# A change to a kernel

A Trainium2 kernel in raw Bass. Each change is traced through the code before it is run; then its result is given, and at the end why.

## The inputs

From the reference program:

~~~python
D_MODEL = 2048
BATCH = 1
SEQ = 256
DEPTH = 1
DEC_BATCH = 8
DEC_SEQ = 8
PAST_LEN = 256
PAGE_SIZE = 128
GLA_HEADS = 4
GLA_DK = 128
GLA_DV = 256
GLA_KW = GLA_HEADS * GLA_DK
GLA_VW = GLA_HEADS * GLA_DV
GLA_RANK = 16
GLA_TAU = 16.0
GLA_CHUNK = 64
FOX_HEADS = 8
FOX_DH = 128
FOX_W = FOX_HEADS * FOX_DH
FOX_BLOCK = 128
D_FF = ((8 * D_MODEL + 3 * 256 - 1) // (3 * 256)) * 256
EPS = 1e-6
IN_SPLITS = (GLA_KW, GLA_KW, GLA_VW, GLA_VW, GLA_RANK, FOX_W, FOX_W, FOX_W, FOX_HEADS, D_MODEL, D_MODEL)
D_IN = 2 * GLA_KW + 2 * GLA_VW + GLA_RANK + 3 * FOX_W + FOX_HEADS + 2 * D_MODEL
kernel_name = 'gla_fox_parallel_hybrid_step'
_drawn_inputs = setup_inputs
def setup_inputs(seed: int = 0) -> dict:
    key = jax.random.key(seed)
    ks = jax.random.split(key, 24)
    f32 = jnp.float32
    n_pages = PAST_LEN // PAGE_SIZE
    n_pool = (DEC_BATCH * n_pages * 5) // 4
    nrm = lambda k, shape, scale: jax.random.normal(k, shape, f32) * scale
    gain = lambda k, shape: 1.0 + 0.02 * jax.random.normal(k, shape, f32)
    page_table = jax.random.permutation(ks[6], n_pool)[: DEC_BATCH * n_pages].reshape(DEC_BATCH, n_pages).astype(jnp.int32)
    return {
        'x_prompt': nrm(ks[0], (BATCH, SEQ, D_MODEL), 1.0),
        'x_sample': nrm(ks[1], (DEC_BATCH, DEC_SEQ, D_MODEL), 1.0),
        'cache_k': nrm(ks[2], (DEPTH, n_pool, PAGE_SIZE, FOX_HEADS, FOX_DH), 1.0),
        'cache_v': nrm(ks[3], (DEPTH, n_pool, PAGE_SIZE, FOX_HEADS, FOX_DH), 1.0),
        'cache_lf': jax.nn.log_sigmoid(2.0 + jax.random.normal(ks[4], (DEPTH, n_pool, PAGE_SIZE, FOX_HEADS), f32)),
        'state_gla': nrm(ks[5], (DEPTH, DEC_BATCH, GLA_HEADS, GLA_DK, GLA_DV), 0.5),
        'page_table': page_table,
        'g_attn': gain(ks[7], (DEPTH, D_MODEL)),
        'w_in': nrm(ks[8], (DEPTH, D_MODEL, D_IN), D_MODEL ** -0.5),
        'w_gla_a2': nrm(ks[9], (DEPTH, GLA_RANK, GLA_KW), GLA_RANK ** -0.5),
        'b_gla_a': nrm(ks[10], (DEPTH, GLA_KW), 0.1),
        'b_fox_f': 2.0 + nrm(ks[11], (DEPTH, FOX_HEADS), 0.1),
        'g_gla_norm': gain(ks[12], (DEPTH, GLA_VW)),
        'w_pa': nrm(ks[13], (DEPTH, GLA_VW, D_MODEL), GLA_VW ** -0.5),
        'w_pb': nrm(ks[14], (DEPTH, FOX_W, D_MODEL), FOX_W ** -0.5),
        'w_o': nrm(ks[15], (DEPTH, D_MODEL, D_MODEL), D_MODEL ** -0.5),
        'g_ffn': gain(ks[16], (DEPTH, D_MODEL)),
        'w_gate': nrm(ks[17], (DEPTH, D_MODEL, D_FF), D_MODEL ** -0.5),
        'w_up': nrm(ks[18], (DEPTH, D_MODEL, D_FF), D_MODEL ** -0.5),
        'w_down': nrm(ks[19], (DEPTH, D_FF, D_MODEL), D_FF ** -0.5),
        'g_final': gain(ks[20], (D_MODEL,)),
    }
def setup_inputs(seed=0):
    import zlib
    import numpy as np
    out = dict(_drawn_inputs(seed))
    spreads = {}
    factors = {'g_gla_norm': 8.0, 'g_ffn': 4.158, 'g_final': 8.266, 'cache_lf': 3.441}
    for name, (base, spread) in spreads.items():
        noise = np.random.default_rng([zlib.crc32(name.encode()), seed]).standard_normal(out[name].shape)
        drawn = base * np.exp(spread * noise) if base else spread * noise
        out[name] = __import__('jax').numpy.asarray(drawn.astype(out[name].dtype))
    for name, factor in factors.items():
        out[name] = (out[name] * factor).astype(out[name].dtype)
    return out
~~~

## The kernel

This version passes the check below. Parts that the changes do not touch are left out, as marked.

~~~python
from contextlib import ExitStack
import numpy as np
import concourse.bass as bass
from concourse import mybir
F32 = mybir.dt.float32
F32R = mybir.dt.float32r
I32 = mybir.dt.int32
I8 = mybir.dt.int8
ALU = mybir.AluOpType
ACT = mybir.ActivationFunctionType
AX = mybir.AxisListType.X
ds = bass.ds
P = 128
EPS = 1e-6
NEVER = -3.0e38
SLOTS = 4
LEAD = 2
UNIT = 8
D, SEQ, NB, NT = 2048, 256, 8, 8
SAMPLE = NB * NT
T = SEQ + SAMPLE
GH, DK, DV = 4, 128, 256
FH, DH = 8, 128
PAGE, PAGES, POOL = 128, 2, 20
RANK = 16
KT = D // P
VT = DV // P
CH = 64
# ... lines 29 to 44 left out
TURNS, JOBS = GH, 20
TURN_UNITS = 2 * JOBS
U_PROJECT = 2
# ... lines 48 to 52 left out
J_PROJECT = 1
J_MERGE = J_PROJECT + TURNS * JOBS
# ... lines 55 to 57 left out
V0, V1, Q, K, R0, R1, FOX, GATES = 0, 1, 2, 3, 4, 5, 6, 12
G_ATTN, G_FFN, G_FINAL, G_GLA, B_GLA, B_FOX = 0, KT, 2 * KT, 3 * KT, 3 * KT + GH * VT, 3 * KT + GH * VT + GH
FOX_AT = (21, 31)
SIGNALS = """
weights_landed_0 weights_landed_1 weights_landed_2 weights_landed_3 pages_landed gains_landed a2_landed lf_past_landed
x_landed_0 x_landed_1 x_landed_2 x_landed_3 x_landed_4 x_landed_5 x_landed_6 x_landed_7
# ... lines 64 to 70 stand in the diff
gla_sum_spread gla_mean_ready gla_rstd_rough gla_out_ready gla_high_ready gla_low_ready
fox_rows_ready fox_qk_done fox_v_turned fox_logits_done fox_scores_ready fox_max_ready fox_tok_copies fox_exp_ready
fox_rows_done fox_probs_ready fox_max_s_ready fox_probs_turned fox_probs_t_ready fox_exp_s_ready fox_probs_s_ready
# ... lines 74 to 85 left out
def hybrid_step(nc, xT, cache_kT, cache_v, cache_lf, state_gla, page_table, gains_in, w_gla_a2, w_narrow, w_project,
                w_merge, w_out, w_gate_up, w_down_a, w_down_b, yT, state_prompt, state_sample, kT, vT, lfT):
    with ExitStack() as ctx:
# ... lines 89 to 91 left out
        high = sb("weights_high", [P, SLOTS, UNIT * P], F32R)
        low = sb("weights_low", [P, SLOTS, UNIT * P], F32R)
        a_high = sb("a_high", [P, KT, T], F32R)
        a_low = sb("a_low", [P, KT, T], F32R)
        b_high = sb("b_high", [P, KT, T], F32R)
        b_low = sb("b_low", [P, KT, T], F32R)
        gates = sb("gates", [P, 2 * KT, T])
        fox_qkv = sb("fox_qkv", [P, 2, 3, T])
        rstd_x = sb("rstd_x", [P, T])
        aux = sb("aux", [P, T])
        area = sb("area", [P, 6656])
# ... lines 103 to 106 left out
        def part(at, *shape, rows=P, start=0):
            n = 1
            for s in shape:
                n *= s
            v = area[start:start + rows, at:at + n]
            if len(shape) == 2:
                v = v.rearrange("p (a b) -> p a b", a=shape[0])
            return v
        x_raw = gates[:, 0:KT, :]
        decay_all = gates[:, 24:28, :]
        gla_v = gates[0:CH, 28:32, :].rearrange("p a b -> p (a b)").rearrange("p (c v) -> p c v", c=NC + 1)
        squares_x = gates[:, 16:20, :].rearrange("p (c a) b -> p c (a b)", c=2)
# ... lines 119 to 124 stand in the diff
        k_end = part(0, NC, DK, rows=CH)
        k_end_late = part(512, NB // 2, DK, rows=CH)
        states = part(1024, NC, DV)
        states_s = part(2048, NB, DV)
        decay = part(4096, T)
        q_dec = part(4416, T)
        k_inv = part(4736, T)
        k_end_f = part(5056, T)
        e_r = part(4736, VT, T)
        v_f = part(5376, VT, T)
        k_end_early = part(5376, NB // 2, DK, rows=CH)
        squares = part(5376, VT, T)
        o_gla = part(5376, VT, T)
        silu_r = part(6016, VT, T)
        keys = part(0, NB * PAGES, DH)
        values = part(2048, NB * PAGES, DH)
        v_tok = part(4096, 3, DH)
        probs = part(4864, 3 * P)
        probs_t = part(5248, 3, P)
        probs_s = part(5632, SAMPLE * 5, rows=SAMPLE)
# ... lines 145 to 151 stand in the diff
        square = part(0, T)
        sum_sq = part(320, T)
        rstd = part(640, T)
        rtmp = part(960, T)
        mean = part(1280, T)
        gate_s = part(1600, T)
        silu_g = part(1920, T)
        up_s = part(2240, T)
        hidden = part(2560, T)
        ident = sb("ident", [P, P])
        ones = sb("ones", [P, P])
        later = sb("later", [P, P])
# ... lines 164 to 169 left out
        pages = sb("pages", [1, NB * PAGES], I32)
        suffix = sb("suffix", [P, NB, PAGES, FH])
        c_tok = sb("c_tok", [P, 3, FH])
        stat = sb("stat", [P, 16])
        psum = ctx.enter_context(nc.psum_tensor("banks", [P, 8, 512], F32))
        def bank(b, a=0, n=512, rows=P):
            return psum[0:rows, b, a:a + n]
        def bank3(b, a, m, n, rows=P):
            return psum[0:rows, b, a:a + m * n].rearrange("p (m n) -> p m n", m=m)
        on = {name: ctx.enter_context(nc.semaphore(name)) for name in SIGNALS}
        landed = [on[f"weights_landed_{s}"] for s in range(SLOTS)]
        block = ctx.enter_context(nc.Block())
        @block.sync
        def _(sp):
            def load(u, source):
# ... lines 185 to 210 stand in the diff
                                     ).then_inc(on["states_landed"], 16)
                    for j, at in enumerate((22, 28)):
                        if at <= s < at + 2:
                            if s == at and j == 0:
                                sp.wait_ge(on["gla_inter_done"], i + 1)
                                sp.wait_ge(on["state_prompt_stored"], 16 * (i + 1))
# ... lines 217 to 223 stand in the diff
                            if s == at and j == 0:
                                sp.wait_ge(on["state_sample_stored"], 16 * (i + 1))
# ... lines 226 to 232 stand in the diff
                if s == 27:
                    sp.wait_ge(on["merged_ready"], 4)
                    sp.dma_start(gates[:, 4:8, :], xT[:, 0:4, :]).then_inc(on["x_back_0"], 16)
                if s == 31:
                    sp.wait_ge(on["merged_ready"], 8)
                    sp.dma_start(gates[:, 12:16, :], xT[:, 4:8, :]).then_inc(on["x_back_1"], 16)
            for s in range(2 * KT):
                load(U_OUT + s, w_out[s])
                if s == 3:
                    sp.wait_ge(on["merged_ready"], 12)
                    sp.dma_start(gates[:, 20:24, :], xT[:, 8:12, :]).then_inc(on["x_back_2"], 16)
                if s == 7:
                    sp.wait_ge(on["merged_ready"], 16)
                    sp.dma_start(gates[:, 28:32, :], xT[:, 12:16, :]).then_inc(on["x_back_3"], 16)
            for c in range(CHUNKS):
                for s in range(4 * CT):
                    load(U_FFN + U_CHUNK * c + s, w_gate_up[4 * CT * c + s])
                for m in range(KT):
                    load(U_FFN + U_CHUNK * c + 4 * CT + 2 * m, w_down_a[KT * c + m])
                    load(U_FFN + U_CHUNK * c + 4 * CT + 2 * m + 1, w_down_b[KT * c + m])
            for g in range(0, 4, 2):
                sp.wait_ge(on[f"y_ready_{g}"], 1)
                sp.dma_start(yT[:, 4 * g:4 * g + 4, :], gates[:, 8 * g + 4:8 * g + 8, :]).then_inc(on["y_stored"], 16)
            sp.wait_ge(on["y_stored"], 64)
        @block.gpsimd
        def _(pool):
            steps = [0]
            def link(instruction):
                steps[0] += 1
                instruction.then_inc(on["pool_steps"], 1)
                pool.wait_ge(on["pool_steps"], steps[0])
            pool.memset(ones[:, :], 1.0).then_inc(on["ones_ready"], 1)
# ... lines 265 to 273 stand in the diff
            pool.wait_ge(on["ones_ready"], 1)
            link(pool.affine_select(out=later[:, :], in_=ones[:, :], compare_op=ALU.is_gt, fill=0.0, base=0,
                                    pattern=[[-1, P]], channel_multiplier=1))
            link(pool.memset(keep_gla[:, :, :], 1.0))
            link(pool.affine_select(out=keep_gla[:, :, :], in_=keep_gla[:, :, :], compare_op=ALU.is_ge,
                                    fill=0.0, base=0, pattern=[[0, NC + 1], [1, CH]], channel_multiplier=-1))
            for base, pattern, mult in ((0, [[-NT, NB], [0, NT]], 1), (NT - 1, [[NT, NB], [0, NT]], -1)):
# ... lines 281 to 283 left out
            for base, pattern, mult in ((0, [[-NT, NB]], 1), (NT - 1, [[NT, NB]], -1)):
# ... lines 285 to 287 left out
            link(pool.affine_select(out=minus_head[:, :], in_=minus_head[:, :], compare_op=ALU.not_equal,
                                    fill=-1.0, base=-64, pattern=[[-1, FH]], channel_multiplier=1))
# ... lines 290 to 293 left out
            for base, pattern, mult in ((0, [[-NT, NB], [0, NT]], 1), (NT - 1, [[NT, NB], [0, NT]], -1),
                                        (0, [[-1, SAMPLE]], 1)):
# ... lines 296 to 301 stand in the diff
            pool.wait_ge(on["state_prompt_stored"], 16 * TURNS)
            pool.wait_ge(on["state_sample_stored"], 16 * TURNS)
# ... lines 304 to 306 left out
        def _(act):
            steps = [0]
            def link(instruction):
                steps[0] += 1
                instruction.then_inc(on["scalar_steps"], 1)
                act.wait_ge(on["scalar_steps"], steps[0])
            def prepare(u):
                if u >= UNITS:
                    return
                act.wait_ge(landed[u % SLOTS], 16 * (u // SLOTS + 1))
                if u >= SLOTS:
                    act.wait_ge(on["units_multiplied"], u - SLOTS + 1)
                n = tiles_of(u) * P
                act.activation(high[:, u % SLOTS, 0:n], raw[:, u % SLOTS, 0:n], ACT.Copy).then_inc(on["high_ready"], 1)
            def softplus(e, z, name):
                link(act.activation(e, z, ACT.Abs))
# ... lines 323 to 343 stand in the diff
                    act.activation(k_end_f, k_end_f, ACT.Exp, scale=1.0 / 16).then_inc(on["decay_ready"], 1)
                if s == 10:
                    act.wait_ge(on["gla_turned"], i + 1)
                    act.wait_ge(on["lf_stored"], 16)
                    act.activation(gla_v[:, 0:2, :], bank3(2, 0, 2, DV, CH), ACT.Copy).then_inc(on["gla_v_ready"], 1)
                    act.activation(gla_v[:, 2:4, :], bank3(3, 0, 2, DV, CH), ACT.Copy).then_inc(on["gla_v_ready"], 1)
                    act.activation(gla_v[:, 4, :], bank(4, 0, DV, CH), ACT.Copy).then_inc(on["gla_v_ready"], 1)
                    act.activation(k_end, bank3(5, 0, 4, DK, CH), ACT.Copy).then_inc(on["gla_v_ready"], 1)
# ... lines 352 to 366 left out
                if s == 18:
                    act.wait_ge(on["gla_mean_ready"], i + 1)
                    link(act.activation(decay, k_end_f, ACT.Ln))
                    act.activation(decay, decay, ACT.Exp, scale=-0.5).then_inc(on["gla_rstd_rough"], 1)
# ... lines 371 to 373 left out
            def fox(i, j, step):
                head = 2 * i + j
                if step == -4:
                    act.wait_ge(on["jobs_read"], J_PROJECT + JOBS * i + FOX + 3 * j + 2)
                    act.dma_start(kT[head], fox_qkv[:, j, 1, :]).then_inc(on[f"kv_stored_{j}"], 16)
                if step == -2:
                    act.wait_ge(on["jobs_read"], J_PROJECT + JOBS * i + FOX + 3 * j + 3)
# ... lines 381 to 409 left out
            def sigmoid(g, half, read):
                act.wait_ge(on["jobs_read"], read)
                tiles = gates[:, 8 * g + 4 * half:8 * g + 4 * half + 4, :]
                act.activation(tiles, tiles, ACT.Sigmoid).then_inc(on["sig_ready"], 1)
            def merged_high(m):
                act.wait_ge(on["merged_ready"], m + 1)
                act.activation(a_high[:, m, :], gates[:, tile_a(m), :], ACT.Copy).then_inc(on["merged_high_ready"], 1)
            def scaled_high(m):
# ... lines 418 to 420 left out
                act.activation(square, gates[:, tile_a(m), :], ACT.Square).then_inc(on["square_ready"], 1)
            def y_feature(m):
                act.wait_ge(on["resid_final"], m + 1)
                act.activation(square, gates[:, tile_a(m), :], ACT.Square).then_inc(on["y_square_ready"], 1)
                act.activation(gates[:, tile_b(m), :], gates[:, tile_a(m), :], ACT.Copy,
# ... lines 426 to 429 left out
            prepare(0)
            act.wait_ge(on["gains_landed"], 16)
            for c in range(8):
                act.wait_ge(on[f"x_landed_{c}"], 16)
                for k in (2 * c, 2 * c + 1):
                    act.activation(a_high[:, k, :], x_raw[:, k, :], ACT.Copy, scale=gains[:, G_ATTN + k:G_ATTN + k + 1]
                                   ).then_inc(on["x_high_ready"], 1)
                if c >= 2:
# ... lines 438 to 447 stand in the diff
                    if s == 0 and i > 0:
                        fox(i - 1, 1, 9)
                    if i == 0:
                        first_turn(s)
# ... lines 452 to 454 left out
            for s in range(2 * KT):
                prepare(U_MERGE + s + LEAD)
                if s == 0:
                    fox(TURNS - 1, 1, 9)
                if s < 4:
                    sigmoid(s, 0, J_PROJECT + TURNS * JOBS - 4)
# ... lines 461 to 470 left out
            for c in range(CHUNKS):
                final = c == CHUNKS - 1
                for s in range(U_CHUNK):
# ... lines 474 to 483 left out
                    if 4 <= s <= 4 * CT and s % 4 == 0:
                        f = s // 4 - 1
                        act.wait_ge(on["hidden_ready"], c * CT + f + 1)
                        act.activation(a_high[:, f, :], hidden, ACT.Copy).then_inc(on["hidden_high_ready"], 1)
# ... lines 488 to 493 left out
            for g in range(1, 4, 2):
                act.wait_ge(on[f"y_ready_{g}"], 1)
                act.dma_start(yT[:, 4 * g:4 * g + 4, :], gates[:, 8 * g + 4:8 * g + 8, :]).then_inc(on["y_stored"], 16)
        @block.vector
        def _(dve):
            steps = [0]
            def link(instruction):
                steps[0] += 1
                instruction.then_inc(on["vector_steps"], 1)
                dve.wait_ge(on["vector_steps"], steps[0])
            def prepare(u):
                if u >= UNITS:
                    return
                dve.wait_ge(on["high_ready"], u + 1)
                n = tiles_of(u) * P
                dve.tensor_tensor(low[:, u % SLOTS, 0:n], raw[:, u % SLOTS, 0:n], high[:, u % SLOTS, 0:n].bitcast(F32),
                                  ALU.subtract).then_inc(on["low_ready"], 1)
# ... lines 511 to 515 left out
            def log_sigmoid(z, e):
                return dve.scalar_tensor_tensor(out=z, in0=z, scalar=0.0, in1=e, op0=ALU.min, op1=ALU.subtract)
            def job_read(i, k):
                dve.wait_ge(on["units_multiplied"], U_PROJECT + TURN_UNITS * i + 2 * k + 2)
                out = bank((J_PROJECT + JOBS * i + k) % 2, 0, T)
# ... lines 521 to 527 stand in the diff
                elif k in (R0, R1):
                    link(dve.tensor_tensor(silu_r[:, k - R0, :], out, rstd_x[:, :], ALU.mult))
                    dve.sem_inc(on["r_ready"], 1)
                    dve.sem_inc(on["jobs_read"], 1)
                    return
                elif k < GATES:
# ... lines 534 to 536 left out
                    if n == 0:
                        last = dve.scalar_tensor_tensor(out=fox_qkv[:, j, n, :], in0=out, scalar=DH ** -0.5, in1=rstd_x[:, :],
                                                        op0=ALU.mult, op1=ALU.mult)
                    else:
                        last = dve.tensor_tensor(fox_qkv[:, j, n, :], out, rstd_x[:, :], ALU.mult)
                else:
# ... lines 543 to 563 stand in the diff
                        if h in (0, 3):
                            last.then_inc(on["z_all_ready"], 1)
                    dve.wait_ge(on["e_row_ready"], 1)
                    link(dve.scalar_tensor_tensor(out=lf_rows, in0=z_row, scalar=0.0, in1=e_row, op0=ALU.min, op1=ALU.subtract))
# ... lines 568 to 589 stand in the diff
                                                in1=bank(at, (b % 2) * DV, DV), op0=ALU.mult, op1=ALU.add)
            def silu(i, j):
                dve.wait_ge(on["swish_exp_ready"], 2 * i + j + 1)
                e = e_r[:, j, :]
                link(dve.tensor_scalar(e, e, 1.0, None, ALU.add))
# ... lines 595 to 601 stand in the diff
                    for a, n, t in ((0, NC, CH), (SEQ, NB, NT)):
                        bv = b[:, a:a + n * t].rearrange("p (c t) -> p c t", t=t)
# ... lines 604 to 612 stand in the diff
                    dve.wait_ge(on["gla_v_ready"], i * 4 + 4)
                    for b0, out in ((0, k_end_early), (NB // 2, k_end_late)):
                        dve.tensor_tensor(out, bank(4, DV, DK, CH).unsqueeze(1).to_broadcast([CH, NB // 2, DK]),
                                          own_rows[:, b0:b0 + NB // 2].unsqueeze(2).to_broadcast([CH, NB // 2, DK]), ALU.mult)
                    dve.copy_predicated(attn_gla[:, :, :], keep_gla[:, :, :], bank3(6, 0, NC + 1, CH, CH)
                                        ).then_inc(on["gla_attn_ready"], 1)
                if s == 13:
                    dve.wait_ge(on["gla_states_done"], i + 1)
                    link(dve.tensor_copy(states[:, 0, :], bank(2, 0, DV)))
                    for c in range(1, NC):
                        end = c * CH + CH - 1
                        link(dve.scalar_tensor_tensor(out=states[:, c, :], in0=states[:, c - 1, :], scalar=decay[:, end:end + 1],
# ... lines 625 to 645 left out
                if s == 19:
                    dve.wait_ge(on["gla_rstd_rough"], i + 1)
                    refine(decay, k_end_f, k_inv)
                    for j in range(VT):
                        last = dve.tensor_tensor(o_gla[:, j, :], bank(7 - j, 0, T), decay, ALU.mult)
                    link(last)
                    for j in range(VT):
                        last = dve.scalar_tensor_tensor(out=o_gla[:, j, :], in0=o_gla[:, j, :],
# ... lines 654 to 705 left out
            def gate_a_read(m):
                dve.wait_ge(on["sig_ready"], m // 4 + 1)
                dve.wait_ge(on["units_multiplied"], U_MERGE + m + 1)
                a = gates[:, tile_a(m), :]
                dve.tensor_tensor(a, bank((J_MERGE + m) % 2, 0, T), a, ALU.mult).then_inc(on["jobs_read"], 1)
            def gate_b_read(m):
                dve.wait_ge(on["sig_ready"], 4 + m // 4 + 1)
                dve.wait_ge(on["units_multiplied"], U_MERGE + KT + m + 1)
                a, b = gates[:, tile_a(m), :], gates[:, tile_b(m), :]
                link(dve.tensor_tensor(b, bank((J_MERGE + KT + m) % 2, 0, T), b, ALU.mult))
                dve.sem_inc(on["jobs_read"], 1)
# ... lines 717 to 722 left out
            def out_read(m):
                dve.wait_ge(on[f"x_back_{m // 4}"], 16)
                dve.wait_ge(on["units_multiplied"], U_OUT + 2 * m + 2)
                a, b = gates[:, tile_a(m), :], gates[:, tile_b(m), :]
                link(dve.tensor_tensor(a, bank((J_OUT + m) % 2, 0, T), b, ALU.add))
                dve.sem_inc(on["jobs_read"], 1)
# ... lines 729 to 740 left out
            def down_read(c, m, final):
                dve.wait_ge(on["units_multiplied"], U_FFN + U_CHUNK * c + 4 * CT + 2 * m + 2)
                a = gates[:, tile_a(m), :]
                link(dve.tensor_tensor(a, bank((J_FFN + J_CHUNK * c + 2 * CT + m) % 2, 0, T), a, ALU.add))
                dve.sem_inc(on["jobs_read"], 1)
# ... lines 746 to 752 left out
            prepare(0)
            dve.wait_ge(on["gains_landed"], 16)
            for c in range(8):
                for k in (2 * c, 2 * c + 1):
                    dve.wait_ge(on["x_high_ready"], k + 1)
                    dve.scalar_tensor_tensor(out=a_low[:, k, :], in0=x_raw[:, k, :], scalar=gains[:, G_ATTN + k:G_ATTN + k + 1],
                                             in1=a_high[:, k, :].bitcast(F32), op0=ALU.mult, op1=ALU.subtract
                                             ).then_inc(on["x_low_ready"], 1)
                dve.wait_ge(on["x_squared"], c + 1)
                if c == 1:
                    link(dve.tensor_tensor(sum_x, squares_x[:, 0, :], squares_x[:, 1, :], ALU.add))
                    dve.sem_inc(on["x_summed"], 1)
# ... lines 765 to 783 stand in the diff
                        fox(i, j, s - at)
            for s in range(2 * KT):
                prepare(U_MERGE + s + LEAD)
# ... lines 787 to 806 left out
            for c in range(CHUNKS):
                final = c == CHUNKS - 1
                for s in range(U_CHUNK):
# ... lines 810 to 823 left out
                    if s < 4 * CT and s % 4 == 2:
                        f = s // 4
                        dve.wait_ge(on["units_multiplied"], U_FFN + U_CHUNK * c + 4 * f + 2)
                        link(dve.tensor_tensor(gate_s, bank((J_FFN + J_CHUNK * c + 2 * f) % 2, 0, T), rstd, ALU.mult))
                        dve.sem_inc(on["jobs_read"], 1)
                        dve.sem_inc(on["gate_ready"], 1)
                    if 4 <= s <= 4 * CT and s % 4 == 0:
                        f = s // 4 - 1
                        dve.wait_ge(on["units_multiplied"], U_FFN + U_CHUNK * c + 4 * f + 4)
                        link(dve.tensor_tensor(up_s, bank((J_FFN + J_CHUNK * c + 2 * f + 1) % 2, 0, T), rstd, ALU.mult))
                        dve.sem_inc(on["jobs_read"], 1)
# ... lines 835 to 857 left out
        def _(pe):
            def multiply(u, k0, x_high, x_low, b, first, last, ready=None, between=None):
                pe.wait_ge(on["low_ready"], u + 1)
                tiles = tiles_of(u)
                for n in range(tiles):
                    k = k0 + n
                    if ready:
                        ready(k)
                    w_high = high[:, u % SLOTS, n * P:(n + 1) * P]
                    w_low = low[:, u % SLOTS, n * P:(n + 1) * P]
                    pe.matmul(bank(b, 0, T), w_high, x_high[:, k, :], start=first and n == 0, stop=False, skip_group_check=True)
                    pe.matmul(bank(b, 0, T), w_high, x_low[:, k, :], start=False, stop=False, skip_group_check=True)
                    done = pe.matmul(bank(b, 0, T), w_low, x_high[:, k, :], start=False, stop=last and n == tiles - 1,
                                     skip_group_check=True)
                    if n == tiles - 1:
                        done.then_inc(on["units_multiplied"], 1)
                    if between:
                        between(n)
            def turn(out, in_, rows, at=0):
                return pe.transpose(out, in_, ident[at:at + rows, at:at + rows])
# ... lines 878 to 890 stand in the diff
                    pe.matmul(bank(2 + h, 0, T), w_a2[:, h * DK:(h + 1) * DK], ga1, start=True, stop=True
                              ).then_inc(on["a2_multiplied"], 1)
                if s == 6 and n == 0:
                    pe.wait_ge(on["ident_ready"], 1)
                    pe.wait_ge(on["c_rows_ready"], 1)
                    for k in range(3):
# ... lines 897 to 907 stand in the diff
                    if n == 0:
                        pe.wait_ge(on["ident_ready"], 1)
                        pe.wait_ge(on["jobs_read"], J_PROJECT + JOBS * i + K + 1)
                        pe.wait_ge(on["fox_out_read"], 2 * i)
                    cols = slice(n * CH, (n + 1) * CH)
                    pe.matmul(bank(6, n * CH, CH, CH), k_inv[:, cols], q_dec[:, cols], start=True, stop=True)
                    for j in range(VT):
                        turn(bank(2 + n // 2, (n % 2) * DV + j * P, P, CH), v_f[:, j, cols], P)
                    last = turn(bank(5, n * DK, DK, CH) if n < NC else bank(4, DV, DK, CH), k_end_f[:, cols], P)
# ... lines 917 to 959 left out
                if s == 17 and n == 4:
                    pe.wait_ge(on["gla_sum_ready"], i + 1)
                    pe.matmul(bank(5, 0, T), ones[:, :], k_inv, start=True, stop=True).then_inc(on["gla_sum_spread"], 1)
# ... lines 963 to 969 left out
            def fox(i, j, step, n):
                q, k, v = (fox_qkv[:, j, t, :] for t in range(3))
                head = 2 * i + j
                if step == -1:
                    if n == 0:
                        pe.wait_ge(on["jobs_read"], J_PROJECT + JOBS * i + FOX + 3 * j + 1)
                        pe.wait_ge(on["keys_landed"], 16 * NB * PAGES * (head + 1))
# ... lines 977 to 981 left out
                if step == 0:
# ... lines 983 to 985 left out
                    if n == 0:
                        pe.wait_ge(on["jobs_read"], J_PROJECT + JOBS * i + FOX + 3 * j + 3)
# ... lines 988 to 1048 left out
                if step == 7:
                    if n == 0:
                        pe.wait_ge(on["fox_probs_st_ready"], 2 * head + 2)
                        pe.wait_ge(on["values_landed"], 16 * NB * PAGES * (head + 1))
                        add(bank(3, SEQ, SAMPLE), v_tok[0:SAMPLE, 2, :], probs_st[0:SAMPLE, 2, :], start=True)
# ... lines 1054 to 1058 left out
            def project_between(i, s, n):
                if i == 0:
                    first_turn(s, n)
# ... lines 1062 to 1073 stand in the diff
                        pe.wait_ge(on["jobs_read"], job - 1)
                    multiply(u, (s % 2) * UNIT, a_high, a_low, job % 2, s % 2 == 0, s % 2 == 1,
                             between=lambda n: project_between(i, s, n))
            def fox_ready(k):
                if k == KT - 1:
                    pe.wait_ge(on["fox_out_read"], FH)
            pe.wait_ge(on["gla_low_ready"], TURNS)
            for m in range(2 * KT):
                job = J_MERGE + m
                pe.wait_ge(on["jobs_read"], job - 1)
                if m == KT:
                    multiply(U_MERGE + m, 8, b_high, b_low, job % 2, True, True, ready=fox_ready)
                else:
                    multiply(U_MERGE + m, 8 * (m // KT), b_high, b_low, job % 2, True, True)
            def merged_ready(k):
                pe.wait_ge(on["merged_low_ready"], k + 1)
            for s in range(2 * KT):
                job = J_OUT + s // 2
                if s % 2 == 0:
                    pe.wait_ge(on["jobs_read"], job - 1)
                multiply(U_OUT + s, (s % 2) * UNIT, a_high, a_low, job % 2, s % 2 == 0, s % 2 == 1,
                         ready=merged_ready if s < 2 else None)
            def scaled_ready(k):
                pe.wait_ge(on["scaled_low_ready"], k + 1)
            def spread(n):
                if n == 7:
                    pe.wait_ge(on["sum_ready"], 1)
                    add(bank(2, 0, T), ones[:, :], sum_sq, start=True, stop=True).then_inc(on["sum_spread"], 1)
            for c in range(CHUNKS):
                for s in range(4 * CT):
                    job = J_FFN + J_CHUNK * c + s // 2
                    if s % 2 == 0:
                        pe.wait_ge(on["jobs_read"], job - 1)
                    multiply(U_FFN + U_CHUNK * c + s, (s % 2) * UNIT, b_high, b_low, job % 2, s % 2 == 0, s % 2 == 1,
                             ready=scaled_ready if c == 0 and s < 2 else None, between=spread if c == 0 and s == 1 else None)
                def hidden_ready(k):
                    pe.wait_ge(on["hidden_low_ready"], CT * c + k + 1)
                for m in range(KT):
                    job = J_FFN + J_CHUNK * c + 2 * CT + m
                    pe.wait_ge(on["jobs_read"], job - 1)
# ... lines 1114 to 1119 left out
            add(bank(2, 0, T), ones[:, :], square, stop=True).then_inc(on["y_spread"], 1)
# ... lines 1121 to 1169 left out
def kernel(**inputs):
# ... lines 1171 to 1174 left out
    args = [nc.dram_tensor(name, a.shape, mybir.dt.from_np(a.dtype), kind="ExternalInput").ap() for name, a in arrays.items()]
    for n, shape in enumerate([(P, KT, T), (GH, DK, DV), (NB, GH, DK, DV), (FH, DH, T), (FH, DH, T), (FH, T)]):
        args.append(nc.dram_tensor(f"out_{n}", shape, F32, kind="ExternalOutput").ap())
# ... lines 1178 to 1190 left out
~~~

## The check

Each version is built for the chip and then run in the instruction-level simulator with its race detector on. The run must end, and the outputs must be finite and agree with the reference within bounds. A version can fail by a data race, a semaphore race, a deadlock, NaN or inf, wrong values, a read of memory that it has not written, or a refusal by the build. The simulator fills memory that was never written with NaN and refuses most reads of bytes that still belong to an earlier tile.

## Change 1, to the kernel above

~~~diff
--- before.py
+++ after.py
@@ -64,7 +64,7 @@
 x_back_0 x_back_1 x_back_2 x_back_3 states_landed keys_landed values_landed
 state_prompt_stored state_sample_stored kv_stored_0 kv_stored_1 lf_stored y_stored
 high_ready low_ready units_multiplied jobs_read vector_steps scalar_steps pool_steps
-ones_ready ident_ready constants_ready x_high_ready x_low_ready x_squared x_summed x_sum_spread x_mean_ready x_rstd_rough
+ones_ready ident_ready constants_ready scan_ready x_high_ready x_low_ready x_squared x_summed x_sum_spread x_mean_ready x_rstd_rough
 z_row_ready e_row_ready lf_rows_ready ga1_ready a2_multiplied z_all_ready e_all_ready c_rows_ready c_turned suffix_done
 to_end_ready decay_ready gla_turned gla_v_ready gla_attn_ready gla_states_done gla_intra_done gla_sample_done
 gla_states_ready gla_states_s_ready gla_o_done gla_inter_done r_ready swish_exp_ready gla_squares gla_sum_ready
@@ -119,6 +119,7 @@
         sum_x = gates[:, 20:22, :].rearrange("p a b -> p (a b)")
         mean_x, tmp_x = gates[:, 16, :], gates[:, 17, :]
         z_all, e_all = gates[:, 16:20, :], gates[:, 20:24, :]
+        scan_gla = gates[:, 8, :]
         z_row, e_row, lf_rows = (gates[0:FH, 28 + n, :] for n in range(3))
         attn_gla = aux[0:CH, :].rearrange("p (c t) -> p c t", c=NC + 1)
         c_rows = aux[64:64 + FH, :]
@@ -145,7 +146,6 @@
         probs_st = part(5952, 3, SAMPLE)
         scores_t = part(6144, PAGES, SAMPLE)
         neg_c = part(6272, T, rows=FH)
-        scan_gla = part(0, T)
         scan_fox = part(320, T, rows=FH)
         ga1 = part(640, T, rows=RANK, start=32)
         w_a2 = part(960, GH * DK, rows=RANK, start=32)
@@ -185,26 +185,32 @@
                 if u >= SLOTS:
                     sp.wait_ge(on["low_ready"], u - SLOTS + 1)
                 sp.dma_start(raw[:, u % SLOTS, 0:tiles_of(u) * P], source).then_inc(landed[u % SLOTS], 16)
-            def page(n):
-                return ds(sp.value_load(pages[0:1, n:n + 1], min_val=0, max_val=POOL - 1), 1)
             sp.dma_start(pages[:, :], page_table.rearrange("b g -> (b g)").rearrange("(o n) -> o n", o=1)
                          ).then_inc(on["pages_landed"], 16)
             load(0, w_narrow[0])
             for c in range(8):
                 sp.dma_start(x_raw[:, 2 * c:2 * c + 2, :], xT[:, 2 * c:2 * c + 2, :]).then_inc(on[f"x_landed_{c}"], 16)
+                if c == 0:
+                    load(1, w_project[0])
                 if c == 3:
-                    load(1, w_narrow[1])
-            load(2, w_project[0])
-            load(3, w_project[1])
+                    load(2, w_narrow[1])
+                if c == 5:
+                    load(3, w_project[1])
             sp.wait_ge(on["pages_landed"], 16)
+            page = []
             for n in range(NB * PAGES):
-                sp.dma_start(suffix[:, n // PAGES, n % PAGES, :], cache_lf[page(n), :, :].rearrange("o k h -> (o k) h")
-                             ).then_inc(on["lf_past_landed"], 16)
+                page.append(ds(sp.value_load(pages[0:1, n:n + 1], min_val=0, max_val=POOL - 1), 1))
+                if n == NB:
+                    load(SLOTS, w_project[SLOTS - U_PROJECT])
             for i in range(TURNS):
                 for s in range(TURN_UNITS):
                     u = U_PROJECT + TURN_UNITS * i + s
-                    if u >= SLOTS:
+                    if u > SLOTS:
                         load(u, w_project[u - U_PROJECT])
+                    if i == 0 and 6 <= s < 10:
+                        for n in range(4 * (s - 6), 4 * (s - 6) + 4):
+                            sp.dma_start(suffix[:, n // PAGES, n % PAGES, :], cache_lf[page[n], :, :].rearrange("o k h -> (o k) h")
+                                         ).then_inc(on["lf_past_landed"], 16)
                     if s == 5:
                         sp.wait_ge(on["fox_pv_done"], 2 * i)
                         sp.dma_start(states_s, state_gla[:, i, :, :].rearrange("b k v -> k b v")
@@ -217,7 +223,7 @@
                             if s == at and j == 1:
                                 sp.wait_ge(on["fox_qk_done"], 2 * i + 1)
                             for n in range(8 * (s - at), 8 * (s - at) + 8):
-                                sp.dma_start(keys[:, n, :], cache_kT[page(n), 2 * i + j, :, :].rearrange("o d k -> (o d) k")
+                                sp.dma_start(keys[:, n, :], cache_kT[page[n], 2 * i + j, :, :].rearrange("o d k -> (o d) k")
                                              ).then_inc(on["keys_landed"], 16)
                     for j, at in enumerate((26, 36)):
                         if at <= s < at + 4:
@@ -226,7 +232,7 @@
                             if s == at and j == 1:
                                 sp.wait_ge(on["fox_pv_done"], 2 * i + 1)
                             for n in range(4 * (s - at), 4 * (s - at) + 4):
-                                sp.dma_start(values[:, n, :], cache_v[page(n), :, 2 * i + j, :].rearrange("o k d -> (o k) d")
+                                sp.dma_start(values[:, n, :], cache_v[page[n], :, 2 * i + j, :].rearrange("o k d -> (o k) d")
                                              ).then_inc(on["values_landed"], 16)
             for s in range(2 * KT):
                 load(U_MERGE + s, w_merge[s])
@@ -265,9 +271,6 @@
             link(pool.memset(ident[:, :], 0.0))
             pool.affine_select(out=ident[:, :], in_=ident[:, :], compare_op=ALU.not_equal, fill=1.0, base=0,
                                pattern=[[-1, P]], channel_multiplier=1).then_inc(on["ident_ready"], 1)
-            link(pool.memset(scan_gla, 1.0))
-            link(pool.memset(scan_gla[:, 0:SEQ].rearrange("p (c t) -> p c t", t=CH)[:, :, 0:1], 0.0))
-            link(pool.memset(scan_gla[:, SEQ:T].rearrange("p (c t) -> p c t", t=NT)[:, :, 0:1], 0.0))
             link(pool.memset(scan_fox, 1.0))
             link(pool.memset(scan_fox[:, 0:1], 0.0))
             link(pool.memset(scan_fox[:, SEQ:T].rearrange("p (c t) -> p c t", t=NT)[:, :, 0:1], 0.0))
@@ -296,6 +299,12 @@
                 link(pool.affine_select(out=causal_s[:, :], in_=causal_s[:, :], compare_op=ALU.is_ge,
                                         fill=NEVER, base=base, pattern=pattern, channel_multiplier=mult))
             pool.sem_inc(on["constants_ready"], 1)
+            pool.wait_ge(on["x_low_ready"], KT)
+            pool.wait_ge(on["x_squared"], KT // 2)
+            link(pool.memset(scan_gla, 1.0))
+            link(pool.memset(scan_gla[:, 0:SEQ].rearrange("p (c t) -> p c t", t=CH)[:, :, 0:1], 0.0))
+            pool.memset(scan_gla[:, SEQ:T].rearrange("p (c t) -> p c t", t=NT)[:, :, 0:1], 0.0
+                        ).then_inc(on["scan_ready"], 1)
             pool.wait_ge(on["lf_rows_ready"], 1)
             pool.dma_start(lfT[:, :], lf_rows).then_inc(on["lf_stored"], 16)
             pool.wait_ge(on["lf_stored"], 16)
@@ -323,21 +332,21 @@
                 link(act.activation(e, e, ACT.Exp, scale=-1.0))
                 act.activation(e, e, ACT.Ln, bias=1.0).then_inc(on[name], 1)
             def first_turn(s):
-                if s == 0:
+                if s == 2:
                     act.wait_ge(on["x_mean_ready"], 1)
                     link(act.activation(rstd_x[:, :], mean_x, ACT.Ln))
                     act.activation(rstd_x[:, :], rstd_x[:, :], ACT.Exp, scale=-0.5).then_inc(on["x_rstd_rough"], 1)
-                if s == 2:
+                if s == 3:
                     act.wait_ge(on["z_row_ready"], 1)
                     softplus(e_row, z_row, "e_row_ready")
-                if s == 3:
+                if s == 4:
                     act.wait_ge(on["z_all_ready"], 1)
                     softplus(e_all[:, 0, :], z_all[:, 0, :], "e_all_ready")
-                if s == 4:
+                if s == 8:
                     act.wait_ge(on["z_all_ready"], 2)
                     softplus(e_all[:, 1:4, :], z_all[:, 1:4, :], "e_all_ready")
             def gla(i, s):
-                if s == (4 if i == 0 else 0):
+                if s == (5 if i == 0 else 0):
                     act.wait_ge(on["to_end_ready"], i + 1)
                     act.activation(decay, decay_all[:, i, :], ACT.Exp, scale=1.0 / 16).then_inc(on["decay_ready"], 1)
                     act.activation(k_inv, decay_all[:, i, :], ACT.Exp, scale=-1.0 / 16).then_inc(on["decay_ready"], 1)
@@ -438,10 +447,8 @@
                     act.wait_ge(on["x_summed"], max(1, c - 2))
                 act.activation(squares_x[:, c % 2, :], x_raw[:, 2 * c:2 * c + 2, :].rearrange("p a b -> p (a b)"), ACT.Square
                                ).then_inc(on["x_squared"], 1)
-                if c == 3:
-                    prepare(1)
-            prepare(2)
-            prepare(3)
+                if c in (0, 3, 4):
+                    prepare(1 + (0, 3, 4).index(c))
             for i in range(TURNS):
                 for s in range(TURN_UNITS):
                     prepare(U_PROJECT + TURN_UNITS * i + s + LEAD)
@@ -521,7 +528,8 @@
                 if k in (V0, V1):
                     last = dve.tensor_tensor(v_f[:, k - V0, :], out, rstd_x[:, :], ALU.mult)
                 elif k == Q:
-                    last = dve.scalar_tensor_tensor(out=q_dec, in0=out, scalar=DK ** -0.5, in1=q_dec, op0=ALU.mult, op1=ALU.mult)
+                    last = dve.scalar_tensor_tensor(out=q_dec, in0=out, scalar=DK ** -0.5, in1=q_dec if i else rstd_x[:, :],
+                                                    op0=ALU.mult, op1=ALU.mult)
                 elif k == K:
                     dve.tensor_tensor(k_inv, out, k_inv, ALU.mult)
                     last = dve.tensor_tensor(k_end_f, out, k_end_f, ALU.mult)
@@ -543,21 +551,20 @@
                     last = dve.tensor_tensor(gates[:, 8 * i + k - GATES, :], out, rstd_x[:, :], ALU.mult)
                 last.then_inc(on["jobs_read"], 1)
             def first_turn(s):
-                if s == 0:
+                if s == 2:
                     dve.wait_ge(on["x_sum_spread"], 1)
                     link(dve.tensor_scalar(mean_x, bank(7, 0, T), 1.0 / D, EPS, ALU.mult, ALU.add))
                     dve.sem_inc(on["x_mean_ready"], 1)
-                if s == 1:
                     dve.wait_ge(on["x_rstd_rough"], 1)
                     refine(rstd_x[:, :], mean_x, tmp_x)
-                    dve.wait_ge(on["units_multiplied"], 2)
+                    dve.wait_ge(on["units_multiplied"], 3)
                     dve.tensor_tensor(ga1, psum[32:32 + RANK, 6, 0:T], rstd_x[32:32 + RANK, :], ALU.mult
                                       ).then_inc(on["ga1_ready"], 1)
                     link(dve.tensor_tensor(z_row, bank(6, 0, T, FH), rstd_x[0:FH, :], ALU.mult))
                     dve.sem_inc(on["jobs_read"], 1)
                     link(dve.tensor_scalar(z_row, z_row, gains[0:FH, B_FOX:B_FOX + 1], None, ALU.add))
                     dve.sem_inc(on["z_row_ready"], 1)
-                if s == 3:
+                if s == 4:
                     for h in range(GH):
                         dve.wait_ge(on["a2_multiplied"], h + 1)
                         last = dve.tensor_scalar(z_all[:, h, :], bank(2 + h, 0, T), gains[:, B_GLA + h:B_GLA + h + 1], None, ALU.add)
@@ -568,22 +575,24 @@
                     dve.sem_inc(on["lf_rows_ready"], 1)
                     dve.wait_ge(on["constants_ready"], 1)
                     dve.tensor_tensor_scan(c_rows, scan_fox, lf_rows, 0.0, ALU.mult, ALU.add).then_inc(on["c_rows_ready"], 1)
-                if s == 4:
+                if s == 5:
                     dve.wait_ge(on["e_all_ready"], 1)
+                    dve.wait_ge(on["scan_ready"], 1)
                     link(log_sigmoid(z_all[:, 0, :], e_all[:, 0, :]))
                     link(dve.tensor_tensor_scan(decay_all[:, 0, :], scan_gla, z_all[:, 0, :], 0.0, ALU.mult, ALU.add))
-                if s == 5:
-                    dve.wait_ge(on["e_all_ready"], 2)
-                    link(log_sigmoid(z_all[:, 1:4, :], e_all[:, 1:4, :]))
-                if s in (5, 6, 7):
-                    h = s - 4
-                    dve.tensor_tensor_scan(decay_all[:, h, :], scan_gla, z_all[:, h, :], 0.0, ALU.mult, ALU.add)
                 if s == 7:
                     dve.wait_ge(on["c_turned"], 1)
                     dve.tensor_copy(c_tok[:, 0:2, :], bank3(2, 0, 2, FH))
                     dve.tensor_copy(c_tok[0:SAMPLE, 2, :], bank(2, 2 * FH, FH, SAMPLE))
+                if s == 9:
                     dve.wait_ge(on["suffix_done"], 1)
-                    link(dve.tensor_copy(suffix[:, :, :, :].rearrange("p b g h -> p (b g h)"), bank(3, 0, NB * PAGES * FH)))
+                    link(dve.tensor_copy(suffix[:, :, :, :].rearrange("p b g h -> p (b g h)"), bank(7, 0, NB * PAGES * FH)))
+                if s == 27:
+                    dve.wait_ge(on["e_all_ready"], 2)
+                    link(log_sigmoid(z_all[:, 1:4, :], e_all[:, 1:4, :]))
+                if s in (28, 29, 37):
+                    h = 1 + (28, 29, 37).index(s)
+                    link(dve.tensor_tensor_scan(decay_all[:, h, :], scan_gla, z_all[:, h, :], 0.0, ALU.mult, ALU.add))
             def sample_state(b, at):
                 end = SEQ + b * NT + NT - 1
                 return dve.scalar_tensor_tensor(out=states_s[:, b, :], in0=states_s[:, b, :], scalar=decay[:, end:end + 1],
@@ -595,7 +604,7 @@
                 link(dve.reciprocal(e, e))
                 link(dve.tensor_tensor(silu_r[:, j, :], silu_r[:, j, :], e, ALU.mult))
             def gla(i, s):
-                if s == (4 if i == 0 else 0):
+                if s == (5 if i == 0 else 0):
                     if i:
                         dve.wait_ge(on["fox_pv_done"], 2 * i)
                     b = decay_all[:, i, :]
@@ -604,9 +613,13 @@
                         link(dve.tensor_tensor(k_end_f[:, a:a + n * t].rearrange("p (c t) -> p c t", t=t),
                                                bv[:, :, t - 1:t].to_broadcast([P, n, t]), bv, ALU.subtract))
                     dve.sem_inc(on["to_end_ready"], 1)
-                if s == 5:
+                if s == (5 if i else 7):
                     dve.wait_ge(on["decay_ready"], 3 * i + 3)
-                    dve.tensor_tensor(q_dec, decay, rstd_x[:, :], ALU.mult)
+                    if i:
+                        dve.tensor_tensor(q_dec, decay, rstd_x[:, :], ALU.mult)
+                    else:
+                        dve.wait_ge(on["jobs_read"], J_PROJECT + Q + 1)
+                        dve.tensor_tensor(q_dec, decay, q_dec, ALU.mult)
                     dve.tensor_tensor(k_inv, k_inv, rstd_x[:, :], ALU.mult)
                     link(dve.tensor_tensor(k_end_f, k_end_f, rstd_x[:, :], ALU.mult))
                 if s == 11:
@@ -765,19 +778,19 @@
                 if c > 1:
                     link(dve.tensor_tensor(sum_x, sum_x, squares_x[:, c % 2, :], ALU.add))
                     dve.sem_inc(on["x_summed"], 1)
-                if c == 3:
-                    prepare(1)
-            prepare(2)
-            prepare(3)
+                if c in (0, 3, 4):
+                    prepare(1 + (0, 3, 4).index(c))
             for i in range(TURNS):
                 for s in range(TURN_UNITS):
                     prepare(U_PROJECT + TURN_UNITS * i + s + LEAD)
                     if s == 0 and i > 0:
                         job_read(i - 1, JOBS - 1)
                         fox(i - 1, 1, 9)
+                    if i == 0 and s == 2:
+                        first_turn(s)
                     if s >= 2 and s % 2 == 0:
                         job_read(i, s // 2 - 1)
-                    if i == 0:
+                    if i == 0 and s > 2:
                         first_turn(s)
                     gla(i, s)
                     for j, at in enumerate(FOX_AT):
@@ -878,13 +891,13 @@
             def add(out, lhsT, rhs, start=False, stop=False):
                 return pe.matmul(out, lhsT, rhs, start=start, stop=stop, skip_group_check=True)
             def first_turn(s, n):
-                if s == 0 and n == 4:
+                if s == 2 and n == 0:
                     pe.wait_ge(on["ones_ready"], 1)
                     pe.wait_ge(on["x_summed"], 7)
                     add(bank(7, 0, T), ones[:, :], sum_x[:, 0:T], start=True)
                     add(bank(7, 0, T), ones[:, :], sum_x[:, T:2 * T], stop=True).then_inc(on["x_sum_spread"], 1)
-                if s == 2 and 3 <= n < 3 + GH:
-                    h = n - 3
+                if s == 4 and n < GH:
+                    h = n
                     if h == 0:
                         pe.wait_ge(on["a2_landed"], 16)
                         pe.wait_ge(on["ga1_ready"], 1)
@@ -897,11 +910,11 @@
                         rows = P if k < 2 else SAMPLE
                         last = turn(bank(2, FH * k, FH, rows), c_rows[:, k * P:k * P + rows], FH, 64)
                     last.then_inc(on["c_turned"], 1)
-                if s == 6 and n == 2:
+                if s == 8 and n == 2:
                     pe.wait_ge(on["lf_past_landed"], 16 * NB * PAGES)
                     pe.wait_ge(on["constants_ready"], 1)
-                    add(bank(3, 0, NB * PAGES * FH), later[:, :], suffix[:, :, :, :].rearrange("p b g h -> p (b g h)"), start=True)
-                    add(bank(3, 0, NB * PAGES * FH).rearrange("p (b g h) -> p b g h", b=NB, g=PAGES)[:, :, 0, :], ones[:, :],
+                    add(bank(7, 0, NB * PAGES * FH), later[:, :], suffix[:, :, :, :].rearrange("p b g h -> p (b g h)"), start=True)
+                    add(bank(7, 0, NB * PAGES * FH).rearrange("p (b g h) -> p b g h", b=NB, g=PAGES)[:, :, 0, :], ones[:, :],
                         suffix[:, :, 1, :], stop=True).then_inc(on["suffix_done"], 1)
             def gla(i, s, n):
                 if s == 9 and n <= NC:
@@ -1062,12 +1075,21 @@
                 gla(i, s, n)
                 for j, at in enumerate(FOX_AT):
                     fox(i, j, s - at, n)
-            def x_ready(k):
-                pe.wait_ge(on["x_low_ready"], k + 1)
-            for u in range(2):
-                multiply(u, u * UNIT, a_high, a_low, 6, u == 0, u == 1, ready=x_ready)
+            for c in range(KT // 2):
+                for u, b in ((2 * (c // 4), 6), (2 * (c // 4) + 1, J_PROJECT % 2)):
+                    pe.wait_ge(on["low_ready"], u + 1)
+                    for k in (2 * c, 2 * c + 1):
+                        pe.wait_ge(on["x_low_ready"], k + 1)
+                        n = k % UNIT
+                        w_high = high[:, u, n * P:(n + 1) * P]
+                        w_low = low[:, u, n * P:(n + 1) * P]
+                        pe.matmul(bank(b, 0, T), w_high, a_high[:, k, :], start=k == 0, stop=False, skip_group_check=True)
+                        pe.matmul(bank(b, 0, T), w_high, a_low[:, k, :], start=False, stop=False, skip_group_check=True)
+                        done = pe.matmul(bank(b, 0, T), w_low, a_high[:, k, :], start=False, stop=k == KT - 1, skip_group_check=True)
+                        if n == UNIT - 1:
+                            done.then_inc(on["units_multiplied"], 1)
             for i in range(TURNS):
-                for s in range(TURN_UNITS):
+                for s in range(2 if i == 0 else 0, TURN_UNITS):
                     u = U_PROJECT + TURN_UNITS * i + s
                     job = J_PROJECT + JOBS * i + s // 2
                     if s % 2 == 0 and job > J_PROJECT + 1:
~~~

### Trace

1. The hunks, in order.
 - `scan_ready` joins SIGNALS.
 - `scan_gla` moves from area 0:320 to `gates[:, 8, :]`.
 - SP: load order changes, page indices are read once into a list, and the suffix loads move to turn 0, s = 6..9.
 - Pool: the `scan_gla` memsets move after `constants_ready`.
 - ACT: `first_turn` steps become 2, 3, 4, 8; `gla` starts at s = 5; the prepares move to c = 0, 3, 4.
 - DVE: turn-0 Q skips the decay factor; `first_turn` moves; the suffix goes to bank 7 at s = 9; scans for h = 1..3 go to 28, 29, 37; the decay scaling goes to s = 7.
 - PE: narrow units (0, 2; bank 6) interleave with project units (1, 3; bank 1), and turn 0 starts at s = 2.

2. Unit numbering. `load(1, w_project[0])`, `load(2, w_narrow[1])`, `load(3, w_project[1])`, `load(SLOTS, w_project[2])`, then `u > SLOTS` gives u = 5 with `w_project[3]`. Nothing is skipped or doubled. `load(4)` waits `low_ready` 1, so raw slot 0 has been read by both ACT and DVE.

3. PE preamble. c = 0..3 uses u = 0 into bank 6 and u = 1 into bank 1; c = 4..7 uses u = 2 and 3. `n = k % UNIT` reaches 7 at c = 3 and c = 7, so `units_multiplied` goes 1 (u0), 2 (u1), 3 (u2), 4 (u3). Does `start=k == 0` in one group clear the other? The Trainium skill's PSUM page limits the clear to one bank, and these are banks 6 and 1. DVE waits 3 for the narrow sum, and `job_read(0, 0)` waits 2 + 0 + 2 = 4. Both counts fit. The main loop then opens u = 4, job 2, bank 0.

4. Does the preamble hang? At c = 0 PE needs `low_ready` 2: ACT and DVE both run prepare(1) at c = 0, and SP loads it with no wait. At c = 4 it needs 3 and 4, from prepares at c = 3 and c = 4. ACT's square at c = 2 needs `x_summed` 1, which DVE gives at c = 1, after prepare(1). No cycle there.

5. Turn 0, s = 2. DVE runs prepare(4), (5), (6); the last needs `units_multiplied` 3 on ACT, from the preamble. Then `first_turn(2)` waits `x_sum_spread`, which PE issues at s = 2, n = 0, inside u = 4, needing `low_ready` 5, `ones_ready` and `x_summed` 7. DVE raises `x_mean_ready`; ACT at s = 2 answers with `x_rstd_rough`; DVE refines. DVE then reads bank 6 and raises `jobs_read` to 1, and `job_read(0, 0)` makes it 2. That order matters because V0 multiplies by `rstd_x`, and the new `if i == 0 and s == 2: first_turn(s)` comes before it. PE at s = 4, job 3, waits 2 and reuses bank 1 after V0 was read.

6. s = 3 and 4. ACT s = 3 takes `z_row_ready` from DVE s = 2. PE s = 4, n = 0..3, waits `ga1_ready` and writes banks 2..5. DVE s = 4 does V1 (units 6, finished by PE s = 3), reads those banks, then takes `e_row_ready`. ACT s = 4 needs `z_all_ready` 1. `z_all` reuses tiles 16..19, where `mean_x` and `tmp_x` sit; their last use was the s = 2 refine on DVE, and ACT's read of `mean_x` precedes `x_rstd_rough`. `e_all` tiles 20 and 21 cover `sum_x`, whose PE read ended before `x_sum_spread`. Ordered.

7. `scan_gla` in gates tile 8. Could Pool overwrite live `x_raw`? It waits `x_low_ready` 16, which follows every `a_high` copy, and `x_squared` 8. All readers of tile 8 are covered. The three memsets are linked, so no Pool write overtakes another, and the last raises `scan_ready`. DVE waits it at s = 5. Turn-0 gates fill tiles 0..7 (`8 * i + k - GATES`); tile 8 is first rewritten in turn 1, s = 26, by DVE itself, after the scan at s = 37 of turn 0. Pool's wait delays nothing the x phase needs: `ones_ready` and `constants_ready` come earlier.

8. Late scans. z tiles 17..19 and e tiles 21..23 are untouched by turns 0 and 1; turn 2 rewrites them at s >= 26. ACT s = 8 makes e[1:4] after `z_all_ready` 2, and DVE s = 27 waits `e_all_ready` 2. h = 1 is scanned at 28, needed in turn 1, s = 0; h = 3 at 37, needed in turn 3. Each is linked. Leaving the area also removes a clash: `k_end` at 0:512 is written at s = 10, while these scans now run later.

9. Q and decay. DVE s = 5 makes `to_end_ready`; ACT s = 5 gives `decay_ready` 3. Q is read at s = 6 into `q_dec` as out * scale * `rstd_x`, raising `jobs_read` to 4 (narrow, V0, V1, Q). At s = 7 DVE waits `J_PROJECT + Q + 1` = 4, so the write has completed before `q_dec = decay * q_dec`. The product equals the old one. `k_inv` and `k_end_f` are scaled at s = 7 with a link, before K at s = 8. PE s = 9 waits 5, after all of these. Turns 1..3 keep s = 5 and the old formula.

10. Suffix. SP issues four loads in each of s = 6..9, 16 * 16 = 256 in total, and PE s = 8, n = 2 waits the full 256. Can SP's s = 9 block on PE? Its `load(11)` needs `low_ready` 8, that is prepare(7), at DVE s = 3. No cycle. Bank 7's earlier reader was DVE at s = 2, before `ga1_ready`, which PE waited at s = 4. DVE s = 9 copies bank 7 with a link. PE's next bank 7 use is in left-out lines; the printed DVE line reads `bank(7 - j, 0, T)` as the GLA output, and its `attn_gla` operand is signalled at DVE s = 11, later than the copy.

11. The linked suffix copy no longer follows the `c_tok` copies at s = 7. Is bank 2 still protected from PE s = 9? The skill's PSUM page calls VectorE's queue strict FIFO, but that alone is issue order. The linked `k_end_f` in `gla(0, 7)` waits for DVE, and K's `jobs_read` 5 comes after it. So the small copies, several instructions earlier, are done.

12. SP keeps 16 loaded page values live and reuses them. Nothing rewrites `pages`, so the values stay right. The Trainium skill does not say how many sequencer registers are free; 16 looks modest, and this stays a small unknown.

13. Weighing: no printed line leaves an access unordered, a count short or a bank shared. The riskiest new access is the Pool write of `scan_gla` over `x_raw` tile 8, closed by `pool.wait_ge(on["x_low_ready"], KT)` with `pool.wait_ge(on["x_squared"], KT // 2)` on one side and `scan_ready` on the other. The remaining doubt is the live page registers and the unseen bank 7 use. The forecast is a pass.

Verdict before the run: it passes the check (chance of passing: 84 in 100).

### Result

The version passed the check. It also gave the right result on a Trainium2 chip.

## Why change 1 passed

A near version failed with a data race:

~~~text
RaceCondition: Single-core race (core 0)
READ(area) without proper synchronization with prior op WRITE(area) which is DVE instruction #57, but this READ is only synchronized with DVE instructions through #55.
Prior Instruction I-5070 : DVE TensorScalarPtr wait:S[units_multiplied]>=8 out=[dt.float32@area_set+4416:[[6656, 128], [1, 320]]] in=[dt.float32@banks_set+512:[[4096, 128], [1, 320]], 0.08838834764831845, dt.float32@rstd_x_set:[[320, 128], [1, 320]]] op0=AluOpType.mult reverse0=False op1=AluOpType.mult reverse1=False apply_transpose=False is_tensor_scalar_addr=False is_scalar_tensor_tensor=True is_tensor_tensor_scan=False negate_second_output=False  update:S[jobs_read]++1
[cut]
~~~

From that version to this one:

~~~diff
--- before.py
+++ after.py
@@ -619,4 +619,5 @@
                         dve.tensor_tensor(q_dec, decay, rstd_x[:, :], ALU.mult)
                     else:
+                        dve.wait_ge(on["jobs_read"], J_PROJECT + Q + 1)
                         dve.tensor_tensor(q_dec, decay, q_dec, ALU.mult)
                     dve.tensor_tensor(k_inv, k_inv, rstd_x[:, :], ALU.mult)
~~~

The easiest place to break is the new turn-0 path for `q_dec`. At s = 6, `job_read` for Q writes `q_dec` with an unlinked instruction that only increments `jobs_read`. At s = 7 the same engine reads it in `dve.tensor_tensor(q_dec, decay, q_dec, ALU.mult)`.

The wait for `decay_ready` cannot cover that write: ACT computes the decays after `to_end_ready`, raised at s = 5, before Q is read. `dve.wait_ge(on["jobs_read"], J_PROJECT + Q + 1)` closes it. The value is 1 + 2 + 1 = 4, reached by the narrow sum, V0, V1 and Q.

The near version lacks only that line. Its message names the write: `units_multiplied` >= 8 is Q's wait (2 + 4 + 2), area+4416 is `q_dec`, and banks+512 is bank 1. The reader is cut off, but the one added line stands directly before that multiply, the first printed read of `q_dec` after Q's write; the read is synchronized only through #55 while the write is #57.

The rule comes from the message and the Trainium skill's VectorE page: program order on one engine does not make a read after a write safe. The page also says one intervening DVE op removed the stale reads it measured, and other DVE ops stand between here, so harm from the near version on a chip is unclear and not run. This version gave the right result on a chip.

The trace in hindsight. The forecast was right. Step 9 decided it: it takes the wait to 4, counts the four increments, and concludes Q's write has completed, which is the ordering the near version lacked. The closing step names a different access as riskiest, the Pool write of `scan_gla`.

Step 7 is false in "The three memsets are linked": two are; the third carries `scan_ready` instead, and follows the second's link, so its conclusion stands.

Step 10's later bank 7 use rested on left-out lines, and step 12's register count on a guess; the pass on simulator and chip settles that the build accepts the 16 live page values and shows no fault from bank 7.

To carry over. When a change makes a Vector instruction read a buffer that an earlier Vector instruction wrote, check for a wait on a semaphore that the write itself or a Vector compute instruction after it increments, and recount its value, or for an explicit drain; a wait on another engine's signal issued from earlier work does not cover it.
